# A change to a kernel

A Trainium2 kernel in raw Bass. Each change is traced through the code before it is run; then its result is given, and at the end why.

## The inputs

From the reference program:

~~~python
D_MODEL = 1024
BATCH = 1
SEQ = 256
DEPTH = 2
HEAD_DIM_ATTN = 64
N_HEADS_SB = 8
N_HEADS_DIL = 8
WIDTH_SB = N_HEADS_SB * HEAD_DIM_ATTN
WIDTH_DIL = N_HEADS_DIL * HEAD_DIM_ATTN
ATTN_WIDTH = WIDTH_SB + WIDTH_DIL
DIL_CONFIGS = ((128, 1), (512, 4), (2048, 16))
Q_BLOCK = 128
NUM_BUCKETS = 32
MAX_DISTANCE = 2048
N_HEADS_MLSTM = 8
HEAD_DIM_MLSTM = D_MODEL // N_HEADS_MLSTM
MLSTM_WIDTH = N_HEADS_MLSTM * HEAD_DIM_MLSTM
MLSTM_CHUNK = 128
CONV_WIDTH = 4
FORGET_BIAS_LO = 3.0
FORGET_BIAS_HI = 6.0
D_FF = 2816
N_EVEN = (DEPTH + 1) // 2
N_ODD = DEPTH // 2
EPS = 1e-6
N_EVEN_2 = (DEPTH + 1) // 2
N_ODD_2 = DEPTH // 2
HEAD_DIM = 64
NEG = -1e30
BIG = 1e30
NORM_EPS = 1e-6
N_BUCKETS = 32
MAX_DISTANCE_2 = 1024
N_BIAS_HEADS = 8
NSA_HEADS = 8
NSA_KV_HEADS = 2
NSA_GROUP = NSA_HEADS // NSA_KV_HEADS
CMP_LEN = 32
CMP_STRIDE = 16
CMP_HIDDEN = 256
SLC_BLOCK = 64
SLC_TOPN = 16
NSA_WINDOW = 512
NSA_QBLOCK = 128
MOBA_HEADS = 8
MOBA_BLOCK = 256
MOBA_TOPK = 3
MLA_HEADS = 4
def setup_inputs(seed=0):
    out = dict(first_inputs(seed))
    for name, value in second_inputs(seed + 1).items():
        if name != "x":
            out[name + "_2"] = value
    return out
def setup_inputs(seed=0):
    import zlib
    import numpy as np
    out = dict(_drawn_inputs(seed))
    spreads = {}
    factors = {'mlstm_head_g': 3.473,
     'rel_table_2': 3.129,
     'final_norm_2': 8.362,
     'norm_mix_2': 8.0,
     'norm_ffn_2': 3.498,
     'nsa_pos_k_2': 8.0,
     'nsa_pos_v_2': 8.0,
     'nsa_ck_w1_2': 4.53,
     'nsa_ck_w2_2': 5.074,
     'mla_q_norm_2': 8.0,
     'mla_kv_norm_2': 8.0,
     'mla_w_q_up_2': 3.111,
     'swa_sinks_2': 46.57}
    for name, (base, spread) in spreads.items():
        noise = np.random.default_rng([zlib.crc32(name.encode()), seed]).standard_normal(out[name].shape)
        drawn = base * np.exp(spread * noise) if base else spread * noise
        out[name] = jnp.asarray(drawn.astype(out[name].dtype))
    for name, factor in factors.items():
        out[name] = (out[name] * factor).astype(out[name].dtype)
    return out
~~~

## The kernel

This version passes the check below. Parts that the changes do not touch are left out, as marked.

~~~python
import math
from contextlib import ExitStack
import numpy as np
import concourse.bass as bass
from concourse import mybir
F32 = mybir.dt.float32
F32R = mybir.dt.float32r
ALU = mybir.AluOpType
ACT = mybir.ActivationFunctionType
AX = mybir.AxisListType
P = 128
T = 256
TT = T // P
D = 1024
KT = D // P
DH = 64
H = 8
FF = 2816
FC = FF // 256
E = 16
FE = 512
# ... lines 22 to 30 left out
MH = 4
VW = P + 1
# ... lines 33 to 38 stand in the diff
    log_part = 16 + (scaled * np.float32(16)).astype(np.int32)
    return np.where(d < 16, d, np.minimum(log_part, 31))
# ... lines 41 to 52 left out
C_IOTA = C_FLIP + P
# ... lines 54 to 56 left out
def shape_constants():
# ... lines 58 to 61 left out
    for at, mask in ((C_STICK, np.where(j > p, 0, NEG)), (C_MINCL, j >= p)):
# ... lines 63 to 85 left out
    rows = np.zeros((32, 5, W3), np.float32)
# ... lines 87 to 94 left out
def spread(ap, axis, n):
    dims = [list(x) for x in ap.ap]
    return bass.AP(ap.tensor, ap.offset, dims[:axis] + [[0, n]] + dims[axis:])
def build(nc, I, out):
    ctx = ExitStack()
    with ctx:
# ... lines 101 to 116 left out
        ccol = sb("ccol", [P, KT])
        bias_addr = -(-nc.sbuf_base // 32) * 32
        biasT = sb("biasT", [P, H, W3])
        big_addr = -(-nc.sbuf_base // 32) * 32
        big = sb("big", [P, 8192])
        wide_addr = -(-nc.sbuf_base // 32) * 32
# ... lines 123 to 128 stand in the diff
        small = sb("small", [P, 512])
        aux = sb("aux", [P, 1664])
# ... lines 131 to 134 left out
        psum = ctx.enter_context(nc.psum_tensor("psum", [P, 8, 512], F32))
        wh = [sb(f"wh{i}", [P, SLOT], F32R) for i in range(2)]
        wh += [nc.alloc_sbuf_tensor_at(f"wh{2 + i}", [P, SLOT], F32R, offset=wide_addr + 4 * SLOT * i) for i in range(2)]
# ... lines 138 to 143 stand in the diff
        rowbuf = nc.dram_tensor("bias_rows", (3, H, P, W3), F32, kind="Internal").ap()
        onerow = nc.dram_tensor("bias_row", (3, H, W3), F32, kind="Internal").ap()
        loaded = [sem(f"slot{i}_loaded") for i in range(RING)]
        piece_used = sem("piece_used")
        split = sem("piece_split")
        high = sem("high")
# ... lines 150 to 200 left out
        slots_set = sem("slots_set")
        slot_weights = sem("slot_weights")
        slot_weights_out = sem("slot_weights_out")
        gathered, gather_high, gather_low = sem("gathered"), sem("gather_high"), sem("gather_low")
        moe_gated, moe_hidden, moe_turned = sem("moe_gated"), sem("moe_hidden"), sem("moe_turned")
        moe_high, moe_low, moe_added = sem("moe_hidden_high"), sem("moe_hidden_low"), sem("moe_added")
        slots_turned, slots_kept = sem("slots_turned"), sem("slots_kept")
        y_high, y_low, returned = sem("y_high"), sem("y_low"), sem("y_returned")
        half_down, half_added = sem("last_half_down"), sem("last_half_added")
        half_high, half_low = sem("last_half_high"), sem("last_half_low")
# ... lines 211 to 213 left out
        def slot(n, shape):
            k, w = shape
            return ring[n % RING][:, 0:k * w].rearrange("p (k w) -> p k w", k=k)
# ... lines 217 to 235 left out
        GU, DN, GUM = (KT, 256), (2, D), (KT // 2, FE)
# ... lines 237 to 242 left out
        def parts(n, shape):
            k, w = shape
            return [b[:, 0:k * w].rearrange("p (k w) -> p k w", k=k) for b in (wh[n % PARTS], low[n % RING])]
# ... lines 246 to 251 left out
        def moe_index(which, q, half):
            if which == "d":
                return 4 + 6 * q + 4 + half if q < E - 1 else 6 * E - 2 + half
            return (0 if q == 0 else 4 + 6 * (q - 1)) + (2 if which == "u" else 0) + half
# ... lines 256 to 260 left out
        def block_of(q, w):
            return 5 * (q // 4) + w
# ... lines 263 to 289 left out
        M_PRE, M_V = 0, 4096
# ... lines 291 to 293 left out
        N_POS, N_U, N_GT, N_KCMP, N_CS, N_CPT, N_GV = 6656, 6720, 7232, 7360, 7392, 7648, 7904
# ... lines 295 to 300 left out
        def t2(at, scale=1.0):
# ... lines 302 to 337 left out
        PROJ_AT, at = {}, 0
# ... lines 339 to 385 left out
        at, steps = 0, 0
# ... lines 387 to 395 left out
        STAGES = []
# ... lines 397 to 449 left out
        for name, _, _ in STAGES:
# ... lines 451 to 481 left out
        def _(sp):
            def load(n, src, shape):
                if n >= RING:
                    sp.wait_ge(piece_used, n - RING + 1)
                sp.dma_start(slot(n, shape), src).then_inc(loaded[n % RING], 16)
            def chunked(n, source, chunks):
                def piece(which, c):
# ... lines 489 to 516 left out
        def _(pool):
# ... lines 518 to 537 left out
            def adaln(layer, first):
# ... lines 539 to 542 left out
                def load(j):
                    pool.dma_start(ada_w[j % 2], w[first + j // 4][j % 4]).then_inc(ada_in[j % 2], 16)
                def load_ada_bias(turn):
                    pool.dma_start(ada_bias, bias[first + turn]).then_inc(ada_bias_in, 16)
# ... lines 547 to 552 left out
                for j in range(rounds):
                    turn, r = j // 4, j % 4
                    q, total = q0 + turn, ada_sum[turn % 2]
# ... lines 556 to 558 left out
                    piece, n = ada_w[j % 2], 17 * q + 4 * r
# ... lines 560 to 565 left out
                    if r == 3:
                        pool.wait_ge(ada_bias_in, 16 * (q + 1))
                        step(17 * q + 17, total[0:1, :], total[0:1, :], ada_bias, ALU.add)
                        pool.dma_start(modpart[layer][first + turn], total).then_inc(ada_out, 16)
# ... lines 570 to 584 left out
            for s, (name, args, used) in enumerate(STAGES):
                if name == "setup":
# ... lines 587 to 590 left out
                    for i in range(3):
                        pool.dma_start(rowbuf[i], spread(onerow[i], 1, P)).then_inc(rows_out, 16)
# ... lines 593 to 633 left out
        PIECE0, n_piece, extra = [], 0, iter(())
# ... lines 635 to 637 left out
        for name, args, _ in STAGES:
            PIECE0.append(n_piece)
            SQ0.append(n_sq)
            n_piece += (3 * args[0] if name == "ffn" else 6 * E if name == "moe" else len(PROJ[args[0]]) if name == "project"
                        else 4 if name == "outproj" else raw_pieces(name, args))
            n_sq += 2 if name in ("norm", "final") or (name == "residual" and args[0] == "norm") else 0
        SPLIT0 = [PIECE0[s] - sum(raw_pieces(n, a) for n, a, _ in STAGES[:s])
# ... lines 645 to 650 stand in the diff
            if s >= len(STAGES) or STAGES[s][0] not in ("ffn", "project"):
                return []
            if STAGES[s][0] == "ffn":
                return [GU] * 2
            return [(KT, n) for n in WIDTHS[STAGES[s][1][0]][0:2]]
# ... lines 656 to 659 left out
        def wait_tile(eng, s, t):
            if t == 0:
                eng.wait_ge(tile_done, ran(s, "residual") + 1)
            elif STAGES[s - 1][0] == "moe":
                eng.wait_ge(returned, WINDOWS * ran(s, "moe"))
            else:
                eng.wait_ge(piece_used, PIECE0[s])
# ... lines 667 to 674 left out
            eng.wait_ge(gain_in[g % GAINBUFS], 16 * (g // GAINBUFS + 1))
        GB, UB = 4, 6
# ... lines 677 to 683 stand in the diff
        y_sum = [bias_cols[:, D * w:D * (w + 1)] if w < 3 else wide[:, :, :, :].rearrange("p a h w -> p (a h w)")
                 [:, 4096 + D * (w - 3):4096 + D * (w - 2)] for w in range(WINDOWS)]
        y_h, y_l = ([t[:, :, :].rearrange("p k t -> p (k t)")[:, D * i:D * (i + 1)] for i in range(2)] for t in (xh, xl))
        back = [nrmr[:, T * w:T * (w + 1)] for w in range(WINDOWS)]
        R_LOC, R_SLOTW, R_AFF = 800, 808, 900
        def gather_parts(part):
            if part == 0:
# ... lines 691 to 699 stand in the diff
        cv = big[:, M_PRE:M_PRE + 4096].rearrange("p (m t) -> p m t", t=T)
        conv_sum = [wide_flat[:, 4864 + T * i:4864 + T * (i + 1)] for i in range(2)]
# ... lines 702 to 712 left out
        def _(pe):
            def mm(out_, lhsT, rhs, start, stop, **kw):
                return pe.matmul(out_, lhsT, rhs, start=start, stop=stop, **kw)
            def piece_in(n):
                pe.wait_ge(loaded[n % RING], slot_count(n))
            def used(last, n):
                last.then_inc(piece_used, 1)
# ... lines 720 to 726 stand in the diff
                mm(out_, sh, ml, False, False)
                return mm(out_, sl, mh, False, last)
            def both(ap, *index):
                return [a[index] for a in ap]
# ... lines 731 to 739 left out
            def turn_pads():
                pe.wait_ge(setup_dve, 3)
                for i in range(2):
                    for t in range(TT):
                        lo, at = 383 - P * t, 32 * i + 8 * t
# ... lines 745 to 760 left out
            def ffn(s, k, chunks):
                n0 = PIECE0[s]
                c0, h0 = ffn_bases(k)
                steps = 3
                def gate_up_products(c):
                    if c >= 2:
                        pe.wait_ge(hidden, h0 + steps * (c - 1))
                    for which, bank in (("g", GB + c % 2), ("u", UB + c % 2)):
# ... lines 769 to 778 left out
                        last.then_inc(piece_used, 1)
                def down_products(c):
# ... lines 781 to 789 left out
                    if c < chunks - 1:
# ... lines 791 to 794 left out
                        last.then_inc(piece_used, 1)
                    else:
                        for t in range(TT):
# ... lines 798 to 800 left out
                            last.then_inc(tile_done if t == 0 else piece_used, 1)
# ... lines 802 to 806 left out
            def project(s, k, name):
                widths = WIDTHS[name]
                for j, pieces in enumerate(PROJ[name]):
# ... lines 810 to 828 left out
                    last.then_inc(piece_used, 1)
# ... lines 830 to 833 left out
            def outproj(s, k):
                for j in range(4):
# ... lines 836 to 845 left out
                    last.then_inc(piece_used, 1)
# ... lines 847 to 879 left out
            def soft_attention(s, k, names):
# ... lines 881 to 890 left out
                def turn_probs(name, p, side):
                    a = SOFT[name]
                    j, h = a["pair0"] + p, a["pair"](p)[side]
                    pe.wait_ge(expd, 4 * j + 2 * side + 2)
# ... lines 895 to 1096 left out
                mm(psum[:, 5, 8:12], ones, chosen[:, 1], False, True).then_inc(route_pe, 1)
            def gather(k, part):
# ... lines 1099 to 1108 stand in the diff
                        kt, w = per * j + i, width * P
                        for t in range(TT):
                            for rows in (rows_h, rows_l):
                                last = mm(psum[:, bank, i * w:(i + 1) * w], rows[:, t, kt * P:(kt + 1) * P],
                                          onehot[:, t, first:first + width, :].rearrange("p w j -> p (w j)"),
# ... lines 1114 to 1121 left out
            def moe(s, k, layer):
                n0, b0, a0 = PIECE0[s], BLOCKS * k, (BLOCKS - 1) * k
                def gate_up(q):
# ... lines 1125 to 1138 stand in the diff
                                    if q == 0:
                                        pe.wait_ge(slot_weights_out, k + 1)
                                    if before(q, w) >= 0:
# ... lines 1142 to 1170 stand in the diff
                                pe.wait_ge(moe_low, b0 + block_of(q, w) + 1)
                                if before(q, w) >= 0:
                                    pe.wait_ge(moe_added, a0 + before(q, w) + 1)
# ... lines 1174 to 1179 stand in the diff
                                                 both(piece, slice(0, P), i, slice(side * 512, (side + 1) * 512)),
                                                 f == 0, f == 3)
                        last.then_inc(piece_used, 1)
                def turn_hidden(q):
# ... lines 1184 to 1190 stand in the diff
                    pe.wait_ge(moe_gated, b0 + 2)
                    pe.wait_ge(moe_low, b0 + 2)
                    pe.wait_ge(moe_added, a0 + 2)
                    for w in range(WINDOWS):
                        for t in range(TT):
                            at = T * w + P * t
                            last = pe.transpose(psum[:, at // 512, at % 512:at % 512 + P],
                                                onehot[:, t, w, :].bitcast(F32), ident)
# ... lines 1199 to 1211 stand in the diff
                    if w == 0:
                        pe.wait_ge(slots_kept, k + 1)
                        pe.wait_ge(moe_added, a0 + 17)
                    for t in range(TT):
                        for side in range(2):
# ... lines 1217 to 1250 left out
        def _(act):
# ... lines 1252 to 1256 left out
            def high_part(n, shape):
                act.wait_ge(loaded[n % RING], slot_count(n))
                if n >= PARTS:
                    act.wait_ge(piece_used, n - PARTS + 1)
                w = shape[0] * shape[1]
                act.activation(wh[n % PARTS][:, 0:w], ring[n % RING][:, 0:w], ACT.Copy).then_inc(high, 1)
# ... lines 1263 to 1265 left out
            def setup(s, k):
# ... lines 1267 to 1269 left out
                act.activation(small[:, S_R:S_R + 8], small[:, S_R:S_R + 8], ACT.Silu).then_inc(setup_act, 1)
# ... lines 1271 to 1273 left out
            def norm(s, k, m):
                if s == 0:
                    act.wait_ge(x_in, 16)
                for t in range(TT):
# ... lines 1278 to 1280 left out
                    root_mean(stat[:, t:t + 1], D).then_inc(squared, 1)
# ... lines 1282 to 1287 left out
            def ffn(s, k, chunks):
                n0 = PIECE0[s]
                c0, h0 = ffn_bases(k)
# ... lines 1291 to 1293 left out
                def silu_of_gate(c):
                    act.wait_ge(piece_used, chunk_piece(n0, "g", c, chunks) + 1)
                    if c >= 2:
                        act.wait_ge(hidden, h0 + n * (c - 1))
                    act.activation(hT[c % 2][:, :, :], psum[:, GB + c % 2, :].rearrange("p (f t) -> p f t", f=2),
                                   ACT.Silu).then_inc(gated, 1)
# ... lines 1300 to 1308 left out
            def early_highs(s):
                for j, shape in enumerate(early_after(s)):
                    high_part(PIECE0[s + 1] + j, shape)
            def moe(s, k, layer):
# ... lines 1313 to 1319 stand in the diff
                    for j, bank in enumerate(banks):
                        act.wait_ge(gathered, gather_count(k, part, j))
                        act.activation(hi[:, per * j:per * (j + 1), :],
                                       psum[:, bank, :].rearrange("p (k t) -> p k t", k=per), ACT.Copy)\
                            .then_inc(gather_high, 1)
                def silu_of(q):
                    act.wait_ge(piece_used, n0 + moe_index("g", q, 1) + 1)
# ... lines 1327 to 1334 stand in the diff
                        if q >= 1:
                            act.wait_ge(piece_used, n0 + moe_index("d", q - 1, 1) + 1)
                        act.activation(hh[w == 1][:, :, :].rearrange("p f t -> p (f t)"), psum[:, UA[w == 1], :],
                                       ACT.Copy).then_inc(moe_high, 1)
# ... lines 1339 to 1343 left out
                def outputs_high(w):
                    act.wait_ge(moe_added, a0 + 15 + w + 1)
                    if w >= 2:
                        act.wait_ge(returned, WINDOWS * k + w - 1)
                    act.activation(y_h[w % 2], y_sum[w], ACT.Copy).then_inc(y_high, 1)
# ... lines 1349 to 1351 left out
                for m, which, q, half in order_:
# ... lines 1353 to 1358 left out
                    if which == "u" and half == 1 and q == E - 1:
                        outputs_high(2)
                    if q == 0 and which == "u" and half == 1:
# ... lines 1362 to 1368 stand in the diff
                outputs_high(3)
# ... lines 1370 to 1376 stand in the diff
                widths = WIDTHS[name]
                act.wait_ge(ada_out, 16 * {"attn": 3, "mlstm": 9}.get(name, 12))
                for j, pieces in enumerate(PROJ[name]):
                    if j + 2 < len(widths):
                        high_part(PIECE0[s] + j + 2, (KT, widths[j + 2]))
                    act.wait_ge(piece_used, PIECE0[s] + j + 1)
# ... lines 1383 to 1413 left out
            def gates(j):
# ... lines 1415 to 1423 left out
                if j in (6, 8, 10, 12):
                    g = j // 2 - 3
                    act.wait_ge(gates_dve, 8 + 16 * (g + 1))
                    part = big[:, M_PRE + 1024 * g:M_PRE + 1024 * (g + 1)]
# ... lines 1428 to 1432 left out
            def residual(s, k, kind, coef):
                if kind == "norm":
                    for t in range(TT):
# ... lines 1436 to 1439 left out
                        root_mean(stat[:, t:t + 1], D, halved=coef == 0.5).then_inc(squared, 1)
# ... lines 1441 to 1459 left out
            def soft_attention(s, k, names):
                run = pairs_of(names)
                for i, (name, p) in enumerate(run):
# ... lines 1463 to 1465 left out
                    for h in a["pair"](p):
                        for t, (lo, hi) in ((1, (P, W3)), (0, (0, P))):
                            nmx, total = (small[:, a[c] + 2 * h + t:a[c] + 2 * h + t + 1] for c in ("nmx", "sum"))
                            act.activation(wide[:, 0, h, lo:hi], wide[:, 0, h, lo:hi], ACT.Exp, bias=nmx,
                                           accum_out=total).then_inc(expd, 1)
# ... lines 1471 to 1474 left out
                    if names == EVEN_RUN and i == 2:
                        act.wait_ge(piece_used, PIECE0[s] + 4)
# ... lines 1477 to 1510 left out
            def latent(s, k):
# ... lines 1512 to 1520 left out
                act.wait_ge(piece_used, n + 1)
# ... lines 1522 to 1526 left out
                act.wait_ge(piece_used, n + 2)
# ... lines 1528 to 1535 left out
            def router(s, k):
# ... lines 1537 to 1539 left out
                act.activation(route[0:E, R_AFF:R_AFF + T], psum[0:E, 0, 0:T], ACT.Sigmoid).then_inc(route_act, 1)
# ... lines 1541 to 1557 left out
        def _(dve):
# ... lines 1559 to 1566 left out
            def tt(out_, a, b, op):
                return dve.tensor_tensor(out_, a, b, op)
# ... lines 1569 to 1636 left out
            def turn(s, k):
                for q in range(4):
                    f = 4 * (q % 2)
                    place = (slice(0, P), slice(f, f + 4), slice((q // 2) * P, (q // 2 + 1) * P))
                    dve.wait_ge(turn_high, 4 * k + q + 1)
# ... lines 1642 to 1648 stand in the diff
            def outproj(s, k):
                for j in range(len(early(s)), 4):
                    low_part(s, PIECE0[s] + j, GU)
# ... lines 1652 to 1661 left out
            def ffn(s, k, chunks):
                n0 = PIECE0[s]
                c0, h0 = ffn_bases(k)
                n = 3
                def hidden_features(c):
                    h, v = hT[c % 2][:, :, :], h0 + n * c
                    up = psum[:, UB + c % 2, :].rearrange("p (f t) -> p f t", f=2)
                    dve.wait_ge(gated, c0 + c + 1)
                    dve.wait_ge(piece_used, chunk_piece(n0, "u", c, chunks) + 1)
                    tt(h, h, up, ALU.mult).then_inc(hidden, 1)
                    dve.wait_ge(hidden, v + 1)
                    if c >= 2:
                        dve.wait_ge(piece_used, chunk_piece(n0, "d", c - 2, chunks) + 1)
                    dve.tensor_copy(hh[c % 2][:, :, :], h).then_inc(hidden, 1)
                    dve.wait_ge(hidden, v + 2)
                    tt(hl[c % 2][:, :, :], h, hh[c % 2][:, :, :].bitcast(F32), ALU.subtract).then_inc(hidden, 1)
# ... lines 1678 to 1688 left out
            def moe(s, k, layer):
                n0, b0, a0 = PIECE0[s], BLOCKS * k, (BLOCKS - 1) * k
# ... lines 1691 to 1697 stand in the diff
                    for j, bank in enumerate(banks):
                        dve.wait_ge(gather_high, gather_count(k, part, j))
                        to = slice(per * j, per * (j + 1))
                        tt(lo[:, to, :], psum[:, bank, :].rearrange("p (k t) -> p k t", k=per),
                           hi[:, to, :].bitcast(F32), ALU.subtract).then_inc(gather_low, 1)
                def weighted_hidden(q):
# ... lines 1704 to 1728 stand in the diff
                gather_rests(0)
                low_of(0)
                dve.wait_ge(slot_weights, k + 1)
                mark(dve.tensor_copy(weight, psum[:, 5, 16:16 + 4 * WINDOWS]), slot_weights_out, k + 1)
                for m in range(1, PARTS):
                    low_of(m)
                for m, which, q, half in order_:
                    if which == "u" and half == 1:
                        weighted_hidden(q)
# ... lines 1738 to 1744 stand in the diff
                        outputs_low(1)
                    if q == E - 1 and which == "u" and half == 1:
                        outputs_low(2)
                    if which == "d" and half == 1:
                        if q + 1 < E:
                            hidden_low(q + 1)
                            add_outputs(q)
                    if which == "d" and half == 1 and q == E - 2:
                        outputs_low(3)
                        early_lows(s)
# ... lines 1755 to 1766 stand in the diff
            def residual(s, k, kind, coef):
                g = GAIN0[s]
# ... lines 1769 to 1795 left out
            def stick(s, k):
                for p in range(H // 2):
                    dve.wait_ge(stick_pe, p + 1)
                    for lo, hi, bank in ((0, T, p % 2), (T, W3, 6 + p % 2)):
                        tt(wide[:, 0, 2 * p:2 * p + 2, lo:hi],
                           psum[:, bank, 0:2 * (hi - lo)].rearrange("p (h w) -> p h w", h=2),
                           spread(const[:, C_STICK + lo:C_STICK + hi], 1, 2), ALU.add).then_inc(stick_dve, 1)
# ... lines 1803 to 1838 left out
            def scaled_values(name):
# ... lines 1840 to 1844 left out
                if a["pad"] is not None:
                    total = small[:, a["pad"] + 16:a["pad"] + 32].rearrange("p (t h) -> p h t", t=TT)
# ... lines 1847 to 1853 left out
                for t in range(TT):
# ... lines 1855 to 1859 left out
                    else:
                        part = wide_flat[:, 3072 + 512 * t:3584 + 512 * t].rearrange("p (h w) -> p h w", h=heads)
                        link(tt(part, y, f, ALU.mult))
                        dve.wait_ge(scaled, 2 * a["index"])
                        tt(o, o, part, ALU.add).then_inc(scaled, 1)
# ... lines 1865 to 1986 left out
            def blocks(i):
                at = (N_KC, N_VC)[i]
                for v in range(2):
                    for odd in range(2):
                        p0 = 64 * v
                        part = big[p0:p0 + 64, at + odd:at + odd + 1]
# ... lines 1993 to 1996 left out
            def compressed(i):
# ... lines 1998 to 2005 left out
                if i == 4:
                    dve.wait_ge(comp_pe, 3)
                    for v in range(2):
                        rows, at = slice(64 * v, 64 * v + 64), N_KCMP + 16 * v
                        dve.tensor_copy(big[rows, at:at + NCMP], psum[rows, 7, 0:NCMP]).then_inc(comp_dve, 1)
                    tt(vblock.rearrange("p (h w) -> p h w", h=H), spread(psum[:, 7, 64:128], 1, H),
                       spread(const[:, C_BLOCK:C_BLOCK + H], 2, 64), ALU.mult).then_inc(comp_dve, 1)
                if i == 5:
                    dve.wait_ge(cmp_pe, 1)
                    ps = psum[:, 7, 0:256].rearrange("p (g t v n) -> p g t v n", g=4, t=TT, v=2)
                    for v in range(2):
                        heads = slice(4 * v, 4 * v + 4)
                        for t, n in ((0, 7), (1, NCMP)):
                            lo = P * t + 31
# ... lines 2020 to 2024 left out
                    tt(cS, cS, spread(mx, 3, 16), ALU.subtract).then_inc(cmp_dve, 1)
# ... lines 2026 to 2033 left out
                if i in (8, 9):
                    t = i - 8
                    part = wide_flat[:, 3072 + 512 * t:3584 + 512 * t].rearrange("p (h w) -> p h w", h=H)
# ... lines 2037 to 2084 left out
            def router(s, k):
# ... lines 2086 to 2095 left out
                total = at(672, 2)
# ... lines 2097 to 2132 left out
            def place_slots(k, at, ranks, chosen):
                counted = at(688, 3, 4)
                position, pgt, peq = at(704, 1, 4), at(712, 1, 4, 4), at(728, 1, 4, 4)
                first, more, mine = at(764, 4), at(768, 4), at(772, 2, 4)
                seat, seats = at(780, 2), at(784, 2, 5)
                found, groups = at(832, 4, 4), at(848, 4)
                iota = const[:, C_IOTA:C_IOTA + P]
# ... lines 2140 to 2148 left out
                link(dve.scalar_tensor_tensor(out=first, in0=place, scalar=float(P), in1=more,
                                              op0=ALU.mult, op1=ALU.add))
                link(tt(mine, counted[:, 0:2, :], spread(first, 1, TT), ALU.add))
                link(tt(mine, mine, chosen, ALU.mult))
                link(dve.tensor_reduce(seat, mine, AX.X, ALU.add))
# ... lines 2154 to 2161 stand in the diff
                   "outproj": outproj, "residual": residual, "stick": stick, "soft": soft_attention,
                   "mlstm": mlstm, "latent": latent, "router": router, "final": final}
            dve.wait_ge(const_in, 16)
            dve.wait_ge(x_in, 16)
            for s, (name, args, _) in enumerate(STAGES):
# ... lines 2167 to 2181 left out
    I = {name: nc.dram_tensor(f"in_{name}", a.shape, F32, kind="ExternalInput").ap() for name, a in arrays.items()}
# ... lines 2183 to 2186 left out
~~~

## The check

Each version is built for the chip and then run in the instruction-level simulator with its race detector on. The run must end, and the outputs must be finite and agree with the reference within bounds. A version can fail by a data race, a semaphore race, a deadlock, NaN or inf, wrong values, a read of memory that it has not written, or a refusal by the build. The simulator fills memory that was never written with NaN and refuses most reads of bytes that still belong to an earlier tile. The race detector takes semaphore waits and drains, with what follows from them, as order. Queue order serves between TensorE's matmuls and transposes, except in the row-tile case below; on another engine it does not order a compute instruction's write after an earlier compute instruction's read, whatever the distance. It also counts as data races, when nothing orders them, two engines on one PSUM bank and 32-partition quadrant, reads included; two matmuls from different row tiles of one tiling mode into one bank and quadrant; and two Pool instructions in which different Q7 cores both read or both write the same 16 partitions, the cores being counted from each operand's start partition. A wait on an engine's compute instruction covers its earlier compute instructions. Most reads of SBUF or PSUM bytes last written under another tensor's name are refused, padding included.

## Change 1, to the kernel above

~~~diff
--- before.py
+++ after.py
@@ -33,6 +33,7 @@
 WINDOWS = 5
 SLOTS_ALL = WINDOWS * P
 BLOCKS = 20
+HALF = P // 2
 def bucket_table(max_distance, distances):
     d = np.maximum(distances, 0)
     scaled = np.log(np.maximum(d, 1).astype(np.float32) / np.float32(16)) / np.float32(math.log(max_distance / 16))
@@ -123,6 +124,7 @@
         wide = sb("wide", [P, 2, H, W3])
         sq_addr = -(-nc.sbuf_base // 32) * 32
         hT = [sb(f"hT{i}", [P, 2, T]) for i in range(2)]
+        hh_addr = -(-nc.sbuf_base // 32) * 32
         hh = [sb(f"hh{i}", [P, 2, T], F32R) for i in range(2)]
         hl = [sb(f"hl{i}", [P, 2, T], F32R) for i in range(2)]
         PT = [sb(f"PT{i}", [P, W3]) for i in range(2)]
@@ -138,6 +140,7 @@
         bigr = nc.alloc_sbuf_tensor_at("bigr", [P, 8192], F32R, offset=big_addr)
         biasr = nc.alloc_sbuf_tensor_at("biasr", [P, TT, D], F32R, offset=bias_addr)
         tailr = nc.alloc_sbuf_tensor_at("tailr", [P, TT, D], F32R, offset=wide_addr + 8 * SLOT)
+        small_hidden = nc.alloc_sbuf_tensor_at("small_hidden", [P, 2 * T], F32, offset=hh_addr)
         sq = nc.alloc_sbuf_tensor_at("squares", [P, D], F32, offset=sq_addr)
         nrmr = nc.alloc_sbuf_tensor_at("nrmr", [P, TT * D], F32R, offset=nrm_addr)
         modpart = nc.dram_tensor("adaln_parts", (2, 6, P, D), F32, kind="Internal").ap()
@@ -645,6 +648,12 @@
                   for s in range(len(STAGES))]
         SPREAD0 = [sum(a[0] in ("ada", "gate") for n, a, _ in STAGES[:s] if n in ("norm", "residual"))
                    for s in range(len(STAGES))]
+        def unsplit(q):
+            return q % 4 == 3
+        def unsplit_until(n):
+            return sum(PIECE0[s] + moe_index(which, q, half) <= n
+                       for s, (name, _, _) in enumerate(STAGES) if name == "moe"
+                       for q in range(E) if unsplit(q) for which in "gud" for half in range(2))
         def early(s):
             if s < len(STAGES) and STAGES[s][0] == "outproj":
                 return [GU] * max(0, 2 - PIECE0[s] % PARTS)
@@ -677,7 +686,7 @@
         route = aux
         GA, UA, YA = (4, 0), (5, 1), (6, 2)
         x23 = [bigr[:, 2048 * i:2048 * (i + 1)].rearrange("p (k t) -> p k t", k=KT) for i in range(2)]
-        x4 = [bigr[:, 4096 + 1024 * i:5120 + 1024 * i].rearrange("p (k t) -> p k t", k=KT) for i in range(2)]
+        x4 = big[:, 4096:5120].rearrange("p (k t) -> p k t", k=KT)
         onehot = bigr[:, 6144:6144 + 2 * SLOTS_ALL].rearrange("p (t w j) -> p t w j", t=TT, j=P)
         rows_h, rows_l = biasr, tailr
         bias_cols = biasT[:, :, :].rearrange("p h w -> p (h w)")
@@ -691,9 +700,9 @@
                 return (xh, xl), 0, 2, (2, 3, 6, 7), 2
             if part == 1:
                 return x23, 2, 2, (2, 3, 6, 7), 2
-            return x4, 4, 1, (4, 0), 4
+            return (x4, None), 4, 1, (4, 0), 4
         def window_x(w, kt):
-            (hi, lo), first, _, _, _ = gather_parts(0 if w < 2 else 1 if w < 4 else 2)
+            (hi, lo), first, _, _, _ = gather_parts(0 if w < 2 else 1)
             return [a[:, kt, (w - first) * P:(w - first + 1) * P] for a in (hi, lo)]
         def gather_count(k, part, j):
             return 10 * k + (0, 4, 8)[part] + j + 1
@@ -720,7 +729,7 @@
                 pe.wait_ge(piece_used, n + 1)
                 pe.nop().then_inc(split, 1)
             def split_in(n):
-                pe.wait_ge(split, n + 1)
+                pe.wait_ge(split, n + 1 - unsplit_until(n))
             def three(out_, stationary, moving, first, last):
                 (sh, sl), (mh, ml) = stationary, moving
                 mm(out_, sh, mh, first, False)
@@ -1099,10 +1108,10 @@
                 _, first, width, banks, per = gather_parts(part)
                 if part == 0:
                     pe.wait_ge(rows_low, 2 * k + 2)
-                    pe.wait_ge(slots_set, 2 * k + 2)
+                    pe.wait_ge(slots_set, 4 * k + 4)
                 for j, bank in enumerate(banks):
                     if part == 1:
-                        pe.wait_ge(gather_low, gather_count(k, 0, j))
+                        pe.wait_ge(gather_low, 8 * k + j + 1)
                     elif part == 2:
                         pe.wait_ge(moe_gated, BLOCKS * k + 2)
                     for i in range(per):
@@ -1125,14 +1134,20 @@
                     for which, banks in (("g", GA), ("u", UA)):
                         for half in range(2):
                             n = n0 + moe_index(which, q, half)
-                            split_in(n)
+                            if unsplit(q):
+                                piece_in(n)
+                            else:
+                                split_in(n)
                             piece = parts(n, GUM)
                             for w in windows_of(q):
                                 if half == 0 and which == "g":
                                     if q == 0:
-                                        pe.wait_ge(gather_low, gather_count(k, 0, 3))
-                                    elif q in (1, 3):
-                                        pe.wait_ge(gather_low, gather_count(k, 2, q // 2))
+                                        pe.wait_ge(gather_low, 8 * k + 4)
+                                    elif q == 1:
+                                        pe.wait_ge(gather_low, 8 * k + 8)
+                                        pe.wait_ge(gather_high, gather_count(k, 2, 0))
+                                    elif q == 3:
+                                        pe.wait_ge(gather_high, gather_count(k, 2, 1))
                                     if before(q, w) >= 0:
                                         pe.wait_ge(moe_gated, b0 + before(q, w) + 1)
                                 if half == 0 and which == "u":
@@ -1142,29 +1157,42 @@
                                         pe.wait_ge(moe_low, b0 + before(q, w) + 1)
                                 for i in range(KT // 2):
                                     kt = i + half * KT // 2
-                                    last = three(psum[:, banks[w == 1], :], window_x(w, kt),
-                                                 both(piece, slice(0, P), i, slice(0, FE)), kt == 0, kt == KT - 1)
+                                    if w < 4:
+                                        last = three(psum[:, banks[w == 1], :], window_x(w, kt),
+                                                     both(piece, slice(0, P), i, slice(0, FE)), kt == 0, kt == KT - 1)
+                                    else:
+                                        for c in range(2):
+                                            seats = slice(HALF * c, HALF * (c + 1))
+                                            last = mm(psum[seats, banks[0], 0:256], x4[:, kt, seats],
+                                                      slot(n, GUM)[:, i, 256 * c:256 * (c + 1)], kt == 0, kt == KT - 1)
                             last.then_inc(piece_used, 1)
                 def last_down():
                     q, w = E - 1, WINDOWS - 1
-                    n, h = n0 + moe_index("d", q, 0), [a[0][:, :, :].rearrange("p f t -> p (f t)") for a in (hh, hl)]
+                    n, h = n0 + moe_index("d", q, 0), small_hidden
                     pe.wait_ge(moe_low, b0 + BLOCKS)
                     pe.wait_ge(moe_added, a0 + BLOCKS - 1)
+                    for part in range(2):
+                        for f in range(4):
+                            if part == 0:
+                                piece_in(n + f // 2)
+                            last = small_down(h, slot(n + f // 2, DN), f, slice(256 * part, 256 * (part + 1)))
+                            if part == 1 and f % 2:
+                                last.then_inc(piece_used, 1)
+                        if part == 0:
+                            last.then_inc(half_down, 1)
+                def small_down(h, piece, f, at):
+                    c0 = f % 2 * P + f // 2 * HALF
                     for side in range(2):
-                        for f in range(4):
-                            if side == 0:
-                                split_in(n + f // 2)
-                            last = three(psum[:, YA[0] + side, :], both(h, slice(0, P), slice(f * P, (f + 1) * P)),
-                                         both(parts(n + f // 2, DN), slice(0, P), f % 2,
-                                              slice(side * 512, (side + 1) * 512)), f == 0, f == 3)
-                            if side == 1 and f % 2:
-                                last.then_inc(piece_used, 1)
-                        if side == 0:
-                            last.then_inc(half_down, 1)
+                        last = mm(psum[HALF * side:HALF * (side + 1), YA[0], at], h[:, c0:c0 + HALF],
+                                  piece[:, f % 2, 512 * side + at.start:512 * side + at.stop], f == 0, f == 3)
+                    return last
                 def down(q):
                     for half in range(2):
                         n = n0 + moe_index("d", q, half)
-                        split_in(n)
+                        if unsplit(q):
+                            piece_in(n)
+                        else:
+                            split_in(n)
                         piece = parts(n, DN)
                         for w in windows_of(q):
                             if half == 0:
@@ -1174,6 +1202,9 @@
                             h = [a[w == 1][:, :, :].rearrange("p f t -> p (f t)") for a in (hh, hl)]
                             for i in range(2):
                                 f = 2 * half + i
+                                if w == 4:
+                                    last = small_down(small_hidden, slot(n, DN), f, slice(0, 512))
+                                    continue
                                 for side in range(2):
                                     last = three(psum[:, YA[w == 1] + side, :],
                                                  both(h, slice(0, P), slice(f * P, (f + 1) * P)),
@@ -1184,7 +1215,7 @@
                     for w in windows_of(q):
                         pe.wait_ge(moe_hidden, b0 + block_of(q, w) + 1)
                         h = hT[w == 1][:, :, :].rearrange("p f t -> p (f t)")
-                        for f in range(4):
+                        for f in range(4 if w < 4 else 2):
                             last = pe.transpose(psum[:, UA[w == 1], f * P:(f + 1) * P], h[:, f * P:(f + 1) * P], ident)
                         last.then_inc(moe_turned, 1)
                 def turn_slots():
@@ -1199,13 +1230,16 @@
                     last.then_inc(slots_turned, 1)
                 def give_back_last():
                     w = WINDOWS - 1
-                    for side in range(2):
-                        pe.wait_ge(half_low, 2 * k + side + 1)
+                    for part in range(2):
+                        pe.wait_ge(half_low, 2 * k + part + 1)
+                        at = slice(256 * part, 256 * (part + 1))
                         for t in range(TT):
                             for i, y in enumerate((y_h, y_l)):
-                                last = mm(psum[:, 2 * t + side, :], back[w][:, t * P:(t + 1) * P],
-                                          y[w % 2][:, side * 512:(side + 1) * 512], False, i == 1)
-                            if side == 1:
+                                for side in range(2):
+                                    rows = slice(HALF * side, HALF * (side + 1))
+                                    last = mm(psum[:, 2 * t + side, at], back[w][rows, t * P:(t + 1) * P],
+                                              y[w % 2][rows, at], False, i == 1)
+                            if part == 1:
                                 last.then_inc(tile_done if t == 0 else returned, 1)
                 def give_back(w):
                     pe.wait_ge(y_low, (WINDOWS - 1) * k + w + 1)
@@ -1313,7 +1347,7 @@
                 n0, b0, a0 = PIECE0[s], BLOCKS * k, (BLOCKS - 1) * k
                 order_ = moe_order()
                 def high_of(m):
-                    if m < len(order_):
+                    if m < len(order_) and not unsplit(order_[m][2]):
                         high_part(n0 + m, DN if order_[m][1] == "d" else GUM)
                 def gather_copies(part):
                     (hi, _), _, width, banks, per = gather_parts(part)
@@ -1327,8 +1361,9 @@
                     for w in windows_of(q):
                         if before(q, w) >= 0:
                             act.wait_ge(moe_turned, b0 + before(q, w) + 1)
-                        act.activation(hT[w == 1][:, :, :].rearrange("p f t -> p (f t)"), psum[:, GA[w == 1], :],
-                                       ACT.Silu).then_inc(moe_gated, 1)
+                        n = FE if w < 4 else FE // 2
+                        act.activation(hT[w == 1][:, :, :].rearrange("p f t -> p (f t)")[:, 0:n],
+                                       psum[:, GA[w == 1], 0:n], ACT.Silu).then_inc(moe_gated, 1)
                 def hidden_high(q):
                     for w in windows_of(q):
                         act.wait_ge(moe_turned, b0 + block_of(q, w) + 1)
@@ -1362,7 +1397,7 @@
                         gather_copies(1)
                         gather_copies(2)
                         hidden_high(0)
-                    if which == "d" and half == 1 and q + 1 < E:
+                    if which == "d" and half == 1 and q + 1 < E and not unsplit(q + 1):
                         hidden_high(q + 1)
                         if q + 1 == 2:
                             keep_slots()
@@ -1370,7 +1405,7 @@
                 early_highs(s)
                 act.wait_ge(returned, WINDOWS * k + 3)
                 for side in range(2):
-                    at = slice(512 * side, 512 * side + 512)
+                    at = slice(256 * side, 256 * side + 256)
                     act.wait_ge(half_added, 2 * k + side + 1)
                     act.activation(y_h[0][:, at], y_sum[WINDOWS - 1][:, at], ACT.Copy).then_inc(half_high, 1)
             def project(s, k, name):
@@ -1642,7 +1677,7 @@
                     tt(xl[place], psum[:, q, :].rearrange("p (a b) -> p a b", a=4), xh[place].bitcast(F32),
                        ALU.subtract).then_inc(turn_low, 1)
             def low_part(s, n, shape):
-                dve.wait_ge(high, SPLIT0[s] + n - PIECE0[s] + 1)
+                dve.wait_ge(high, SPLIT0[s] + n - PIECE0[s] + 1 - unsplit_until(n))
                 w = shape[0] * shape[1]
                 tt(low[n % RING][:, 0:w], ring[n % RING][:, 0:w], wh[n % PARTS][:, 0:w].bitcast(F32), ALU.subtract)\
                     .then_inc(split, 1)
@@ -1691,7 +1726,7 @@
                 order_ = moe_order()
                 weight = route[:, R_SLOTW:R_SLOTW + 4 * WINDOWS]
                 def low_of(m):
-                    if m < len(order_):
+                    if m < len(order_) and not unsplit(order_[m][2]):
                         low_part(s, n0 + m, DN if order_[m][1] == "d" else GUM)
                 def gather_rests(part):
                     (hi, lo), _, width, banks, per = gather_parts(part)
@@ -1704,25 +1739,32 @@
                     dve.wait_ge(piece_used, n0 + moe_index("u", q, 1) + 1)
                     for w in windows_of(q):
                         i = 4 * w + q // 4
-                        h = hT[w == 1][:, :, :].rearrange("p f t -> p (f t)")
+                        n = FE if w < 4 else FE // 2
+                        h = hT[w == 1][:, :, :].rearrange("p f t -> p (f t)")[:, 0:n]
                         dve.wait_ge(moe_gated, b0 + block_of(q, w) + 1)
-                        dve.scalar_tensor_tensor(out=h, in0=h, scalar=weight[:, i:i + 1], in1=psum[:, UA[w == 1], :],
+                        dve.scalar_tensor_tensor(out=h, in0=h, scalar=weight[:, i:i + 1], in1=psum[:, UA[w == 1], 0:n],
                                                  op0=ALU.mult, op1=ALU.mult).then_inc(moe_hidden, 1)
                 def hidden_low(q):
                     for w in windows_of(q):
+                        if w == 4:
+                            dve.wait_ge(moe_turned, b0 + block_of(q, w) + 1)
+                            dve.wait_ge(piece_used, n0 + moe_index("d", q - 1, 1) + 1)
+                            dve.tensor_copy(small_hidden[:, 0:FE // 2], psum[:, UA[0], 0:FE // 2]).then_inc(moe_low, 1)
+                            continue
                         hi, lo = (a[w == 1][:, :, :].rearrange("p f t -> p (f t)") for a in (hh, hl))
-                        dve.wait_ge(moe_high, b0 + block_of(q, w) + 1)
+                        dve.wait_ge(moe_high, (BLOCKS - 4) * k + 4 * (q // 4) + w + 1)
                         tt(lo, psum[:, UA[w == 1], :], hi.bitcast(F32), ALU.subtract).then_inc(moe_low, 1)
                 def add_outputs(q):
                     dve.wait_ge(piece_used, n0 + moe_index("d", q, 1) + 1)
                     for w in windows_of(q):
                         b = YA[w == 1]
-                        y = psum[:, b:b + 2, :].rearrange("p b n -> p (b n)")
+                        n = D if w < 4 else D // 2
+                        y, total = psum[:, b:b + 2, :].rearrange("p b n -> p (b n)")[:, 0:n], y_sum[w][:, 0:n]
                         if q < 4:
-                            dve.tensor_copy(y_sum[w], y).then_inc(moe_added, 1)
+                            dve.tensor_copy(total, y).then_inc(moe_added, 1)
                         else:
                             dve.wait_ge(moe_added, a0 + block_of(q - 4, w) + 1)
-                            tt(y_sum[w], y_sum[w], y, ALU.add).then_inc(moe_added, 1)
+                            tt(total, total, y, ALU.add).then_inc(moe_added, 1)
                 def outputs_low(w):
                     dve.wait_ge(y_high, (WINDOWS - 1) * k + w + 1)
                     tt(y_l[w % 2], y_sum[w], y_h[w % 2].bitcast(F32), ALU.subtract).then_inc(y_low, 1)
@@ -1738,7 +1780,6 @@
                     low_of(m + PARTS)
                     if q == 0 and which == "u" and half == 1:
                         gather_rests(1)
-                        gather_rests(2)
                         hidden_low(0)
                     if q == E - 2 and which == "u" and half == 1:
                         outputs_low(0)
@@ -1755,12 +1796,12 @@
                 total, w = y_sum[WINDOWS - 1], WINDOWS - 1
                 dve.wait_ge(moe_added, a0 + block_of(E - 5, w) + 1)
                 for side in range(2):
-                    at = slice(512 * side, 512 * side + 512)
+                    at = slice(256 * side, 256 * side + 256)
                     if side == 0:
                         dve.wait_ge(half_down, k + 1)
                     else:
                         dve.wait_ge(piece_used, n0 + 6 * E)
-                    tt(total[:, at], total[:, at], psum[:, YA[0] + side, :], ALU.add).then_inc(half_added, 1)
+                    tt(total[:, at], total[:, at], psum[:, YA[0], at], ALU.add).then_inc(half_added, 1)
                     dve.wait_ge(half_high, 2 * k + side + 1)
                     ins = tt(y_l[0][:, at], total[:, at], y_h[0][:, at].bitcast(F32), ALU.subtract)
                     ins.then_inc(half_low, 1)
@@ -2154,8 +2195,10 @@
                 link(dve.scalar_tensor_tensor(out=seats, in0=spread(iota[:, 0:WINDOWS], 1, TT), scalar=-float(P),
                                               in1=spread(seat, 2, WINDOWS), op0=ALU.mult, op1=ALU.add))
                 for t in range(TT):
-                    tt(onehot[:, t], spread(iota, 1, WINDOWS), spread(seats[:, t], 2, P), ALU.is_equal)\
+                    tt(onehot[:, t, 0:4], spread(iota, 1, 4), spread(seats[:, t, 0:4], 2, P), ALU.is_equal)\
                         .then_inc(slots_set, 1)
+                    tt(onehot[:, t, 4].rearrange("p (h j) -> p h j", h=2), spread(iota[:, 0:HALF], 1, 2),
+                       spread(spread(seats[:, t, 4], 1, HALF), 1, 2), ALU.is_equal).then_inc(slots_set, 1)
             def final(s, k):
                 norm(s, k, None)
             fns = {"setup": setup, "norm": norm, "turn": turn, "ffn": ffn, "moe": moe, "project": project,
~~~

### Trace

1. Hunks in order.
- `HALF = 64`; `hh_addr` is taken just before `hh[0]`.
- `small_hidden`: new F32 tensor `[P, 512]` placed over `hh0` (`[P, 2, T]`, F32R, 2048 bytes).
- `unsplit(q)` for q = 3, 7, 11, 15; `unsplit_until(n)` counts their pieces up to n.
- `x4` becomes F32 `big[:, 4096:5120]`, with no low part; `window_x` loses part 2.
- `split_in` and `low_part` subtract `unsplit_until` from the `split` and `high` waits.
- `gather`: `slots_set` 4k+4, `gather_low` 8 per layer.
- `gate_up`: window 4 uses two 64-partition matmuls into banks 4 and 5, columns 0:256.
- `small_down`, `last_down`, `down`: window 4 writes bank 6 in partition halves.
- `turn_hidden`: 2 transposes for w = 4.
- `give_back_last`: 64-row operands into bank `2*t + side`.
- ACT: `high_of` and `hidden_high` skipped for unsplit q; Silu and final copies narrowed.
- DVE: `low_of` skipped, `hidden_low` copies into `small_hidden`, `moe_high` recounted, `gather_rests(2)` removed, sums narrowed, `onehot[:, t, 4]` built as two equal halves.

2. Windows per expert. `windows_of` is left out. `BLOCKS = 20` with `block_of(q, w) = 5*(q//4) + w` gives five blocks per four experts. The new wait `4*(q//4) + w + 1` with 16 highs per layer fits q%4 = 0, 1, 2 covering windows 0 to 3 and q%4 = 3 covering window 4. Blocks (0,0), (4,0) and (12,3) need `moe_high` 1, 5 and 16, and ACT posts 16 per layer. The counts agree.

3. `split` and `high`. For q = 3, `moe_index` gives g 16, 17, u 18, 19, d 26, 27. The pieces 20, 21 (d of q = 2) wait `split` n0+21−4 and n0+22−4; 17 and 18 pieces have been split by then. Piece 22 (g of q = 4) waits n0+19. Piece 28 waits n0+29−6 = n0+23, which is 29 pieces less 6. For q = 15: g 88, 89, u 90, 91, d 94, 95, so 24 per layer, and later stages subtract all 24. `SPLIT0` is printed, but `raw_pieces`, which it calls, is left out; the same subtraction applies to `high`. These close.

4. Do the waits dropped with `high_part` and `low_part` matter? PE now uses `piece_in(n)`, the same `loaded` wait, before reading `slot(n, ...)`. SP reloads a slot after `piece_used >= n - RING + 1`, and `last.then_inc(piece_used, 1)` still ends each piece. `wh[n % PARTS]` reuse still waits `n - PARTS + 1`, which is later than any earlier user.

5. `gather_low` and `slots_set`. DVE now posts 4 + 4 = 8 per layer; the waits 8k+j+1, 8k+4 and 8k+8 are reachable. `gather_high` stays at 10 per layer. Gate of q = 1 overwrites bank 4 after `gather_high` 10k+9, the ACT copy of bank 4; bank 0 is released at 10k+10, waited at q = 3. Which gates use bank 0 between is set by `windows_of`, which is left out; `moe_gated` for a window-1 block is not touched by the diff. `slots_set` has 2 increments × 2 tiles = 4. ACT writes `x4` through `big` and PE reads it through `big`, so the name matches.

6. Window-4 gate and up. `psum[seats, bank, 0:256]` for c = 0, 1 are groups on quadrants 0-1 and 2-3. The Trainium skill, PSUM page, states that a first matmul clears written-bits only over its bank and the quadrants it writes, so the two groups are independent. Both operands are F32 if `ring` is; its declaration is left out, but `high_part` copies from it into F32R `wh`. K = 128, N = 256, output start 0 or 64: legal. Duplicated seats give partitions 0:64 features 0:256 and partitions 64:128 features 256:512.

7. `small_down` index. Transpose block f' holds hidden column 128f'+r in row r, seat half c in columns 64c. Feature chunk f = 2c + f' sits at `f%2*P + f//2*HALF`: 0, 128, 64, 192. That is correct. In `last_down`, part 0 (columns 0:256) completes all four f before part 1's f = 0 clears the bits; data stays.

8. Bank 6 in `last_down`. Before the change, side 0 wrote bank 6 and side 1 wrote bank 7. Now both parts write `psum[..., YA[0], at]`, bank 6, all four quadrants. After part 0, PE posts `half_down` and continues at once with part 1: eight matmuls into columns 256:512, with no wait between. DVE has `dve.wait_ge(half_down, k + 1)` and then reads `psum[:, YA[0], 0:256]`. Does anything hold part 1 back until that read ends? PE's waits `moe_low` and `moe_added` come before part 0; nothing follows. Does DVE wait for part 1? Only side 1 waits `piece_used n0 + 6*E`. Waits earlier on DVE cannot require part 1 without making `half_down` idle, and the printed ones (`outputs_low(3)`, `moe_added`) do not. The PSUM page states that a different address in the same bank and quadrant still collides, and the check counts two engines there as a race. PE write and DVE read on bank 6 are unordered on every schedule.

9. `small_hidden` over `hh0`, met earlier. At q = 3 DVE writes bytes 0:1024 after `piece_used` of d(2,1), PE's last read of `hh0`; PE reads `small_hidden` columns 0:256 after `moe_low`. The names match there. At q = 4, ACT's `hidden_high` rewrites all of `hh0` after `piece_used` of d(3,1), so later `hh0` reads see their own name. ACT's earlier write of `hh0` precedes PE's read, which precedes the DVE copy. This closes.

10. `hT0` for w = 4. ACT writes 0:256 after `moe_turned` of the previous block; the transposes read only 0:256. DVE's copy of bank 5 follows `moe_turned`, and the next up group waits `moe_low`. No ACT reader of bank 5 remains for that block.

11. `y_sum[4]`. At q = 3 the copy fills 0:512 from bank 6, fully written by both sides; q = 7, 11 add to it; the final adds cover 0:256 and 256:512. Every byte read was written.

12. `give_back_last`, after step 8. Row tile 0 writes banks 0 and 2, row tile 64 banks 1 and 3; no bank takes two of these row tiles. These matmuls wait `half_low`, and they accumulate without start onto bits set by earlier `give_back` calls, whose start flags are left out. Whether a full-array matmul and a 64-row matmul count as one tiling mode, the Trainium skill does not say; any such finding would also be a race.

13. Weighing. Counts, names and indices close in steps 2 to 7 and 9 to 11. The fault in step 8 is certain: DVE's side-0 read of bank 6 and PE's part-1 matmuls into bank 6 share all quadrants with no semaphore between them, in the first MoE layer's `last_down`. A build refusal over a left-out dtype is possible but not shown. The run should stop on a PSUM bank data race.

Verdict before the run: it fails with a data race (chance of passing: 7 in 100).

### Result

The version failed with a data race.

~~~text
PsumBankConflict: PSUM bank conflict (core 0): DVE READ(psum) and the earlier PE WRITE(psum) both use PSUM bank 6, partitions 0-31, and nothing orders them: the earlier instruction is PE instruction #10028 and engine DVE is only synchronized with PE instructions through #10021.
Prior Instruction I-12729 :  PE Matmult out=[dt.float32@psum_set+3328:[[4096, 64], [1, 256]]] in=[dt.float32@ring4_set+1280:[[2048, 128], [1, 256]], dt.float32@small_hidden_59_set+192:[[512, 128], [1, 64]]] start_tensor_calc=False stop_tensor_calc=True tile_size=(128, 64) tile_position=(0, 0) 
Current Instruction I-19619 : DVE TensorTensor wait:S[last_half_down]>=1 out=[dt.float32@wide_set+5120:[[6144, 128], [1, 256]]] in=[dt.float32@wide_set+5120:[[6144, 128], [1, 256]], dt.float32@psum_set+3072:[[4096, 128], [1, 256]]] op=AluOpType.add  update:S[last_half_added]++1
~~~

## Trying a fix

Step 8 found this fault. PE instruction #10028 is part 1's f = 3, side 0 matmul at offset 3328, that is bank 6, column 256; DVE's read at 3072 knows PE only through #10021, part 0's end. A repair must give part 1 its own bank, 7, in both writer and reader.

~~~diff
--- before.py
+++ after.py
@@ -1184,5 +1184,5 @@
                     c0 = f % 2 * P + f // 2 * HALF
                     for side in range(2):
-                        last = mm(psum[HALF * side:HALF * (side + 1), YA[0], at], h[:, c0:c0 + HALF],
+                        last = mm(psum[HALF * side:HALF * (side + 1), YA[0] + at.start // 256, at], h[:, c0:c0 + HALF],
                                   piece[:, f % 2, 512 * side + at.start:512 * side + at.stop], f == 0, f == 3)
                     return last
@@ -1802,5 +1802,5 @@
                     else:
                         dve.wait_ge(piece_used, n0 + 6 * E)
-                    tt(total[:, at], total[:, at], psum[:, YA[0], at], ALU.add).then_inc(half_added, 1)
+                    tt(total[:, at], total[:, at], psum[:, YA[0] + side, at], ALU.add).then_inc(half_added, 1)
                     dve.wait_ge(half_high, 2 * k + side + 1)
                     ins = tt(y_l[0][:, at], total[:, at], y_h[0][:, at].bitcast(F32), ALU.subtract)
~~~

Part 0 stays in bank 6; part 1 moves to bank 7, read only after `piece_used` reaches n0 + 6*E. The wait on `moe_added` for BLOCKS - 1 already covers earlier reads of bank 7, and `down`, whose slice starts at 0, keeps bank 6. No count or space changes. What remains is what the stopped run never reached: the 64-row matmuls of `give_back_last`, the accuracy of window 4 and its 64 seats. Chance of passing: 83 in 100.

The patched version stopped with an error in the simulator.

~~~text
RuntimeError: I-12750: start=False matmul into psum outside an open accumulation group in that PSUM bank (none started, already stopped, or the data belongs to another group): missing start=True?
~~~

### A second try, on top of the first

The bank 6 race is gone; a second fault that it hid now shows. The message refuses a `start=False` matmul, I-12750, into a bank with no open accumulation group. In `give_back_last`, `mm` passes False as start and `i == 1` as stop. Part 0 therefore sends stop with `y_l` in each bank `2 * t + side`, and part 1 then adds to columns 256:512 of the same banks. Before the change each bank got one stop, at its last matmul; splitting by columns made it two. I-12750 is likely the first matmul of part 1, into bank 0: part 0 is eight matmuls, but the count back to I-12729 rests on `give_back`, left out. One repair is to stop each bank only in part 1. A new start there would instead clear the bank's bits and overwrite sums.

~~~diff
--- before.py
+++ after.py
@@ -1239,5 +1239,5 @@
                                     rows = slice(HALF * side, HALF * (side + 1))
                                     last = mm(psum[:, 2 * t + side, at], back[w][rows, t * P:(t + 1) * P],
-                                              y[w % 2][rows, at], False, i == 1)
+                                              y[w % 2][rows, at], False, part == 1 and i == 1)
                             if part == 1:
                                 last.then_inc(tile_done if t == 0 else returned, 1)
~~~

Each of banks 0 to 3 now stays open through part 0 and gets its one stop from the `y_l` matmul of part 1, before `tile_done` or `returned` releases it. No count, wait or address changes. The risk is a check that keeps groups by column and finds 0:256 unstopped, though the message speaks of the bank. The accuracy of window 4, its 64 seats and the next layer's use of the banks remain untested. Chance of passing: 82 in 100.

The patched version passed the check.

The pass confirms that separate banks cure the race and that one stop per bank in `give_back_last` ends the refusal. It also answers the forecasts' doubts about window 4's values and the 64-row matmuls, for these inputs. Neither edit adds a wait, so VectorE may still read part 0 while part 1 runs. The first try's claim that a repair must give part 1 its own bank was too strong: a TensorE wait for `half_added` to reach 2k + 1 before part 1 would also order the read and the writes. That I-12750 opens part 1 rests partly on `give_back`, left out. The patched version was not run on a chip.

## Why change 1 failed

The deciding rule is in the Trainium skill, "PSUM — Partial Sum Buffer": two engines must not use one bank and quadrant unordered, even at different columns; on a chip, overlapping accesses raise a collision error, and the colliding reads mostly return wrong data. Before the change `YA[0] + side` kept the halves apart.

For the second fault the simulator's rule decides: a stop closes the bank's group on the quadrants it writes, whatever its columns. That page says the last-matmul flag has no observable effect on hardware, so the second edit only quiets the simulator's check; the first edit is the one that removes a fault that a chip would meet.

The trace in hindsight. The forecast was right: step 8 decided the case. One label in step 2 is likely wrong: the last of the 19 `moe_added` posts that precede `last_down` seems to come from `add_outputs(14)`, so window 3 of the last group would be block (14,3), not (12,3); its `moe_high` count of 16 stands either way. This rests on `windows_of`, left out, as do parts of steps 2 and 5. Step 3 rested on `SPLIT0`, whose `raw_pieces` is left out, and step 6 on the left-out `ring` dtype. The build refusal feared in step 13 did not occur.

The trace missed the second fault. Step 12 looked at start flags and row tiles but not at the stop flag `i == 1`, which part 0 now sent before part 1 added to the same banks. Its forecast that a finding there would be a race did not cover this refusal. The patched version passed with the row tiles of step 12 as they were, so that doubt is settled for the check.

To carry over. When a change folds two PSUM results from separate banks into column halves of one bank, check every early "half done" semaphore: the reader it releases must not touch a bank and quadrant that TensorE goes on writing with no order between the two. When it splits an accumulation by columns, check the stop flags too: each bank's group should stop only at its last matmul.
